# A change to a kernel

A Trainium2 kernel in raw Bass. Each change is traced through the code before it is run; then its result is given, and at the end why.

## The inputs

From the reference program:

~~~python
D_MODEL = 1024
BATCH = 1
SEQ = 2048
DEPTH = 1
CTX_LEN = 256
GRID_W = 64
M_WIDTH = D_MODEL
M_HEADDIM = 64
M_HEADS = M_WIDTH // M_HEADDIM
M_GROUPS = 4
M_HEADS_PER_GROUP = M_HEADS // M_GROUPS
M_STATE = 128
M_XBC = M_WIDTH + 2 * M_GROUPS * M_STATE
M_CONV = 3
M_CHUNK = 128
DT_MIN = 1e-3
DT_MAX = 1e-1
H_WIDTH = D_MODEL
H_ORDER = 2
H_CONV = 3
H_EMB = 33
H_FILTER_HIDDEN = 64
H_DECAY_TARGET = 1e-2
H_FAST_DECAY_PCT = 0.3
H_SLOW_DECAY_PCT = 1.5
NORM_EPS = 1e-6
IN_LAYOUT = (
    ("m_z", M_WIDTH),
    ("m_xbc", M_XBC),
    ("m_dt", 2 * M_HEADS),
    ("h_gate", H_WIDTH),
    ("h_proj", (H_ORDER + 1) * H_WIDTH),
    ("g_m", D_MODEL),
    ("g_h", D_MODEL),
)
ALL_IN_NAMES = ("m_z", "m_xbc", "m_dt", "h_gate", "h_proj", "g_m", "g_h")
IN_TOTAL = M_WIDTH + M_XBC + 2 * M_HEADS + H_WIDTH + (H_ORDER + 1) * H_WIDTH + 2 * D_MODEL
kernel_name = "hybrid_ssd_hyena_gated_prefix_block"
~~~

The reference program's inputs, by name, type and shape:

~~~text
x: float32 [1, 2048, 1024]
c: float32 [1, 1024]
ctx: float32 [1, 256, 1024]
c_ctx: float32 [1024]
ada_w: float32 [1, 1024, 3072]
ada_b: float32 [1, 3072]
norm_w: float32 [1, 1024]
w_in: float32 [1, 1024, 9248]
m_conv_w: float32 [1, 3, 2048]
m_conv_b: float32 [1, 2048]
m_dt_bias: float32 [1, 2, 16]
m_a_log: float32 [1, 2, 16]
m_d: float32 [1, 16]
m_norm_w: float32 [1, 1024]
h_conv_w: float32 [1, 3, 3072]
h_conv_b: float32 [1, 3072]
h_w1: float32 [1, 33, 64]
h_b1: float32 [1, 64]
h_w2: float32 [1, 64, 64]
h_b2: float32 [1, 64]
h_w3: float32 [1, 64, 64]
h_b3: float32 [1, 64]
h_freq: float32 [1, 64]
h_w_out: float32 [1, 64, 4096]
h_bias: float32 [1, 2, 1024]
w_branch_m: float32 [1, 1024, 1024]
w_branch_h: float32 [1, 1024, 1024]
w_out: float32 [1, 1024, 1024]
final_norm_w: float32 [1024]
~~~

## The kernel

This version passes the check below. Parts that the changes do not touch are left out, as marked.

~~~python
from contextlib import ExitStack
from collections import namedtuple
import numpy as np
import concourse.bass as bass
from concourse import mybir
F32 = mybir.dt.float32
F32R = mybir.dt.float32r
ALU = mybir.AluOpType
ACT = mybir.ActivationFunctionType
P = 128
D = 1024
KT = D // P
SEQ = 2048
# ... lines 14 to 17 left out
NCC = CTX // CHUNK
# ... lines 19 to 22 left out
NTAP = 4
KQ = KT // 2
QW = 512
NF = 2 * SEQ
NA = 64
NPL = NA // 2
CB = 256
# ... lines 30 to 32 left out
NBK = D // CB
def banks(ph, n):
    return [ph.ps(f"bank{i}", [P, 512]) for i in range(n)]
# ... lines 36 to 43 left out
    def sb(self, name, shape, dt=F32):
        return self.ctx.enter_context(self.nc.sbuf_tensor(f"{self.tag}_{name}", shape, dt))
    def ps(self, name, shape, dt=F32):
        return self.ctx.enter_context(self.nc.psum_tensor(f"{self.tag}_{name}", shape, dt))
    def sem(self, name):
        self.used.append(self.nc.alloc_semaphore(f"{self.tag}_{name}"))
        return self.used[-1]
    def sems(self, name, n):
        return [self.sem(f"{name}{i}") for i in range(n)]
def phase_modulation(nc, t, keep, rs, hid_s):
    with ExitStack() as ctx:
        ph = Phase(nc, "ada", ctx)
        NH, HW = 2, SEQ // 2
# ... lines 57 to 61 left out
        rows = ph.sb("rows", [2, 2, D])
# ... lines 63 to 72 left out
        ident, ones = ph.sb("ident", [P, P]), ph.sb("ones", [P, P])
# ... lines 74 to 77 left out
        s_mlp, s_deep, s_z, s_arg, s_hid, s_st = (ph.sem(n) for n in ("mlp", "deep", "z_done", "arg_done", "hid_done", "st"))
        s_row, s_rowe, s_cols, s_mod = (ph.sem(n) for n in ("row_mm", "row_out", "cols", "mod"))
        s_x, s_sq, s_ms, s_root, s_rstd = ph.sems("x", 5), ph.sem("sq_done"), ph.sem("ms"), ph.sem("root"), ph.sem("rstd")
# ... lines 81 to 84 left out
        block = ctx.enter_context(nc.Block())
# ... lines 86 to 112 left out
        def _(pool):
            for w in (w1, w2, w3):
                nc.gpsimd.memset(w[:], 0.0).then_inc(s_clear, 1)
            nc.gpsimd.memset(ones[:], 1.0).then_inc(s_clear, 1)
# ... lines 117 to 246 left out
        self.nc, self.mod, self.rows, self.hi, self.lo, self.xb, self.tmp = nc, keep["mod"], rows, hi, lo, xb, tmp
        self.src = t["xT"].rearrange("(k p) t -> k p t", p=P)[:, :, half * 2 * QW:(half + 1) * 2 * QW]
        self.s_x, self.s_scaled, self.s_norm = ph.sems("ox", 2), ph.sem("o_scaled"), ph.sem("o_norm")
# ... lines 250 to 302 left out
        op, src, hi, lo = self.part(k, i)
# ... lines 304 to 309 left out
        op, src, hi, lo = self.part(k, i)
# ... lines 311 to 315 left out
        ph = Phase(nc, "nl", ctx)
# ... lines 317 to 326 left out
        bank = [ph.ps(f"bank{i}", [P, 512]) for i in range(2)]
        s_x, s_xn, s_c = ph.sems("x", 2), ph.sem("xn_done"), ph.sem("c_done")
        s_w, s_mm = ph.sems("w", 4), ph.sem("mm")
        s_taps, s_edge, s_ev, s_tap, s_conv = ph.sem("taps_in"), ph.sem("edge"), ph.sem("ev"), ph.sem("tap"), ph.sem("conv")
        s_res, s_st = ph.sem("res_done"), ph.sems("st", 2)
# ... lines 332 to 334 left out
        block = ctx.enter_context(nc.Block())
# ... lines 336 to 341 left out
            def store(n):
                if n < 2 * KT:
                    sp.wait_ge(s_res, n + 1)
                else:
                    sp.wait_ge(s_ev, NW)
                dst = xbc_c[n * P:(n + 1) * P, :] if n < 2 * KT else dt_c
                sp.dma_start(dst, res[:, n % 2, :]).then_inc(s_st[n % 2], 16)
# ... lines 349 to 371 left out
        def _(pool):
            for k in range(KQ):
                ops.sums(pool, k)
        @block.tensor
        def _(pe):
            for n in range(NW):
                pe.wait_ge(s_w[n % 4], 16 * (n // 4 + 1))
                if n >= 2:
                    pe.wait_ge(s_ev, n - 1)
                out = bank[n % 2][:, 0:CTX]
                for k in range(KT):
                    if n == 0:
                        pe.wait_ge(s_c, k + 1)
                    mm = pe.matmul(out, w[:, n % 4, k * P:(k + 1) * P], c[:, k, :], start=(k == 0), stop=(k == KT - 1))
                mm.then_inc(s_mm, 1)
# ... lines 387 to 454 left out
def phase_in_projection(nc, tag, t, keep, groups, rows, op_hi, op_lo, xbc_c, tok_s, loaded):
    NM = KT + GROUPS
    HW = 2 * QW
# ... lines 458 to 477 left out
        at = [0]
# ... lines 479 to 503 left out
    with ExitStack() as ctx:
        ph = Phase(nc, tag, ctx)
        w, s_w = loaded["w"], loaded["s_w"]
# ... lines 507 to 516 left out
        ident = ph.sb("ident", [P, P])
        bank = [ph.ps(f"bank{b}", [P, QW]) for b in range(4)]
        turned = [ph.ps(f"turned{b}", [P, 512]) for b in range(2)]
        s_sum, s_hi, s_lo, s_mm = ph.sem("sum"), ph.sem("hi"), ph.sem("lo"), ph.sem("mm")
        s_ea, s_ed, s_conv, s_fin, s_st = ph.sem("ev_act"), ph.sem("ev_dve"), ph.sem("conv"), ph.sem("fin"), ph.sems("st", 3)
        s_edge, s_halo, s_taps, s_ident, s_cin = (ph.sem("edge"), ph.sem("halo"), ph.sem("taps_in"), ph.sem("ident_in"),
# ... lines 523 to 529 left out
        block = ctx.enter_context(nc.Block())
# ... lines 531 to 582 left out
        def _(pool):
            for J, job in enumerate(jobs):
# ... lines 585 to 593 left out
                def low(i, src):
                    at = a0[J] + i
# ... lines 596 to 678 left out
        def _(act):
            def split(J, i):
# ... lines 681 to 686 left out
                else:
                    at = {S1: 0, S2: 1, S3: 2, S4: 3}[i]
# ... lines 689 to 693 left out
            def finish(J, m):
                job = jobs[J]
                f = finished(J, m)
                at = order(J).index(m)
# ... lines 698 to 715 left out
            def turned_out(J, m):
                tt = t0[J] + 1 - m
                at = slice(jobs[J].rows[m] * P, (jobs[J].rows[m] + 1) * P)
# ... lines 719 to 780 left out
        def _(dve):
# ... lines 782 to 813 left out
            def conv(J, m, op):
# ... lines 815 to 819 left out
                at = (job.conv + m) * NTAP
# ... lines 821 to 881 left out
def phase_filter_taps(nc, t, keep, tables, hid_s, kern_s):
    NB = SEQ // 512
    with ExitStack() as ctx:
        ph = Phase(nc, "taps", ctx)
# ... lines 886 to 891 left out
        zero = ph.sb("zero", [P, 1])
        res = ph.sb("res", [P, 2, NF])
        ps = [ph.ps(f"ps{i}", [P, 4, 512]) for i in range(2)]
        s_in, s_hid, s_tab = ph.sem("in"), ph.sems("hid_in", 2), ph.sem("tab")
        s_wo, s_win = ph.sems("wo", 2), ph.sem("win")
        s_zero, s_whi, s_ws, s_hi, s_lo = ph.sem("zero"), ph.sem("whi"), ph.sem("ws"), ph.sem("hi"), ph.sem("lo")
        s_tm, s_res, s_fix, s_st = ph.sem("tm"), ph.sem("res"), ph.sem("fix"), ph.sems("st", 2)
        wo_v = t["h_w_out"].rearrange("h (q c) -> h q c", q=4)
        dst = kern_s.rearrange("(o m c) n -> o m c n", o=2, m=KT)
        block = ctx.enter_context(nc.Block())
        @block.sync
        def _(sp):
# ... lines 904 to 908 left out
            for d in range(2):
                for r in range(2):
                    sp.dma_start(hid[r * FH:(r + 1) * FH, d, :], hid_s[d * FH:(d + 1) * FH, :]).then_inc(s_hid[d], 16)
                if d == 0:
                    weights(0)
                    sp.dma_start(trow[:], t["trow"].to_broadcast([P, NF])).then_inc(s_in, 16)
# ... lines 915 to 917 left out
            for m in range(KT):
                for o in range(2):
                    sp.wait_ge(s_fix, 4 * m + 2 * o + 2)
                    sp.dma_start(dst[o, m], res[:, o, :]).then_inc(s_st[o], 16)
                if m + 2 < KT:
                    weights(m + 2)
            for o in range(2):
                sp.wait_ge(s_st[o], 16 * KT)
            sp.wait_ge(s_tab, 16 * len(tables))
        @block.gpsimd
        def _(pool):
            nc.gpsimd.memset(zero[:], 0.0).then_inc(s_zero, 1)
            pool.wait_ge(s_zero, 1)
            for m in range(KT):
                j = m % 2
                pool.wait_ge(s_wo[j], 32 * (m // 2) + 32)
                if m >= 2:
                    pool.wait_ge(s_tm, 4 * (m - 1))
                nc.gpsimd.tensor_tensor(ws[:, j], wo[:, j], zero[:, :, None].to_broadcast([P, 4, P]),
                                        ALU.add).then_inc(s_whi, 1)
                pool.wait_ge(s_whi, m + 1)
                nc.gpsimd.tensor_tensor(ws[FH:P, j], wo[FH:P, j], ws[FH:P, j].bitcast(F32), ALU.subtract).then_inc(s_ws, 1)
                pool.wait_ge(s_ws, m + 1)
        @block.scalar
        def _(act):
            for d in range(2):
                act.wait_ge(s_hid[d], 32)
                nc.scalar.activation(hid_hi[:, d, :], hid[:, d, :], ACT.Copy).then_inc(s_hi, 1)
            act.wait_ge(s_in, 16)
            for m in range(KT):
                if m >= 2:
                    act.wait_ge(s_res, 4 * (m - 1))
                nc.scalar.activation(window[:, m % 2, :], trow[:], ACT.Exp,
                                     scale=keep["par"][:, PAR["delta"] + m:PAR["delta"] + m + 1]).then_inc(s_win, 1)
        @block.tensor
        def _(pe):
            for m in range(KT):
                pe.wait_ge(s_ws, m + 1)
                for o in range(2):
                    for d in range(2):
                        n = 4 * m + 2 * o + d
                        if n < 2:
                            pe.wait_ge(s_lo, n + 1)
                        if n >= 2:
                            pe.wait_ge(s_res, n - 1)
                        for b in range(NB):
                            r = slice(b * 512, (b + 1) * 512)
                            pe.matmul(ps[n % 2][:, b, :], ws[:, m % 2, 2 * d + o, :], hid_hi[:, d, r], start=True,
                                      stop=False)
                            mm = pe.matmul(ps[n % 2][:, b, :], ws[:, m % 2, 2 * d + o, :], hid_lo[:, d, r],
                                           start=False, stop=True)
                        mm.then_inc(s_tm, 1)
        @block.vector
        def _(dve):
            for d in range(2):
                dve.wait_ge(s_hi, d + 1)
                nc.vector.tensor_tensor(hid_lo[:, d, :], hid[:, d, :], hid_hi[:, d, :].bitcast(F32),
                                        ALU.subtract).then_inc(s_lo, 1)
            for m in range(KT):
                dve.wait_ge(s_win, m + 1)
                for o in range(2):
                    if m:
                        dve.wait_ge(s_st[o], 16 * m)
# ... lines 981 to 986 left out
                    at = PAR["h_bias"] + KT * o + m
# ... lines 988 to 993 left out
def phase_filter_spectra(nc, tables, kern_s, spec_s):
# ... lines 995 to 997 left out
    with ExitStack() as ctx:
        ph = Phase(nc, "spec", ctx)
        fk, wf = tables["fk"], tables["wf"]
# ... lines 1001 to 1003 left out
        bank = banks(ph, 8)
        s_ld, s_a, s_ea, s_ev = ph.sems("ld", 4), ph.sem("first"), ph.sem("ev_act"), ph.sem("ev_dve")
        s_b, s_res, s_st = ph.sem("second"), ph.sem("res"), ph.sems("st", 4)
        src = kern_s.rearrange("r (a n) -> (r a) n", n=NA).rearrange("(w g p) n -> w p g n", g=GP, p=P)
        dst = spec_s.rearrange("(w h p a) n -> w h p a n", h=NPL // 2, a=2, p=P)
        block = ctx.enter_context(nc.Block())
        @block.sync
        def _(sp):
            for i in range(NI):
                for c in range(CH):
                    n = CH * i + c
                    if n >= 4:
                        sp.wait_ge(s_a, 2 * (n - 4) + 2)
                    sp.dma_start(xin[:, n % 4], src[i, :, 16 * c:16 * (c + 1), :]).then_inc(s_ld[n % 4], 16)
# ... lines 1018 to 1055 left out
        def _(act):
            for i in range(NI + 1):
                for q in range(16):
                    if i < NI:
                        act.wait_ge(s_a, 16 * i + q + 1)
                        take(nc.scalar.copy, i, q, 0, 0)
                        take(nc.scalar.copy, i, q, 1, 0).then_inc(s_ea, 1)
                    if i > 0:
                        n = 16 * (i - 1) + q
                        act.wait_ge(s_b, n + 1)
                        if n >= 4:
                            act.wait_ge(s_st[n % 4], 16 * (n // 4))
                        nc.scalar.copy(res[:, n % 4].rearrange("p a n -> p (a n)"), bank[4 + n % 4][:]).then_inc(s_res, 1)
                        act.wait_ge(s_res, n + 1)
                        act.dma_start(dst[i - 1, q], res[:, n % 4]).then_inc(s_st[n % 4], 16)
            for r in range(4):
                act.wait_ge(s_st[r], 16 * (16 * NI // 4))
        @block.vector
        def _(dve):
            for i in range(NI):
                for q in range(16):
                    dve.wait_ge(s_a, 16 * i + q + 1)
                    take(nc.vector.tensor_copy, i, q, 0, 1)
# ... lines 1079 to 1162 stand in the diff
                n, (blk, o) = NQ * j + q, convs[j]
                if o == 0 and q % 4 == 0:
                    pe.wait_ge(s_x[blk % 2][q // 4], 16 * (blk // 2 + 1))
                if o == 1 and q == 0:
                    pe.wait_ge(s_gate, 8 * (j - 1))
                if q >= 2:
# ... lines 1169 to 1189 stand in the diff
                n = NR * j + r
                pe.wait_ge(s_tl, NQ * j + 2 * r + 2)
                if n == 0:
                    pe.wait_ge(s_bl, 1)
                if n >= 2:
                    pe.wait_ge(s_gate, n - 1)
# ... lines 1196 to 1223 stand in the diff
                        if j < NV:
                            first(j, 2 * r + e)
                        if j > 0:
                            turn(j - 1, 2 * r + e)
                    if j > 0 and r > 0:
                        last(j - 1, r - 1)
# ... lines 1230 to 1247 stand in the diff
                    if j < NV:
                        act.wait_ge(s_a, NQ * j + q + 1)
                        take(nc.scalar.copy, q, 0, 0)
                        take(nc.scalar.copy, q, 1, 0).then_inc(s_ea, 1)
                    if j > 0:
                        n = NQ * (j - 1) + q
# ... lines 1254 to 1268 stand in the diff
                n = NR * j + r
                blk = convs[j][0]
                c = 4 * j + r // 2
                if r % 2 == 0:
                    dve.wait_ge(s_g[c % 3], 16 * (c // 3 + 1))
# ... lines 1274 to 1287 stand in the diff
                for q in range(NQ):
                    if j < NV:
                        dve.wait_ge(s_a, NQ * j + q + 1)
                        take(nc.vector.tensor_copy, q, 0, 1)
                        take(nc.vector.tensor_copy, q, 1, 1).then_inc(s_ev, 1)
                    if j > 0:
                        turned_low(j - 1, q)
                    if j > 0 and q % 2 == 1 and q > 1:
                        gate(j - 1, q // 2 - 1)
# ... lines 1297 to 1313 stand in the diff
    with ExitStack() as ctx:
        ph = Phase(nc, "dt", ctx)
        raw = ph.sb("raw", [H2, NT * P])
        bias, a_neg = ph.sb("bias", [P, H2]), ph.sb("a", [P, H2])
        x, e, w, m = (ph.sb(n, [P, NT, H2]) for n in ("x", "e", "w", "m"))
        ps = ph.ps("turned", [P, 2, 512])
        sums = [ph.ps(f"sum{i}", [P, 512]) for i in range(6)]
        s_in, s_t, s_v, s_a, s_mm = ph.sem("in"), ph.sem("t"), ph.sem("v"), ph.sem("a"), ph.sem("mm")
        dt, a = ssd["dt"], ph.sb("steps_a", [P, NCC + NCH, 2 * HEADS])
        block = ctx.enter_context(nc.Block())
        @block.sync
        def _(sp):
            sp.dma_start(raw[:, 0:NCC * P], dt_c[0:H2, :]).then_inc(s_in, 16)
            sp.dma_start(raw[:, NCC * P:], dt_s[0:H2, :]).then_inc(s_in, 16)
            sp.dma_start(bias[:], t["m_dt_bias"].to_broadcast([P, H2])).then_inc(s_in, 16)
            sp.dma_start(a_neg[:], t["m_a_log"].to_broadcast([P, H2])).then_inc(s_in, 16)
            for name in ("ident", "masks", "d_row"):
                src = t[name].to_broadcast([P, HEADS]) if name == "d_row" else t[name]
                sp.dma_start(ssd[name][:], src).then_inc(s_in, 16)
        @block.tensor
        def _(pe):
            pe.wait_ge(s_in, 112)
            for c in range(NT):
                mm = pe.transpose(ps[:, c // 16, (c % 16) * H2:(c % 16 + 1) * H2], raw[:, c * P:(c + 1) * P],
                                  ssd["ident"][0:H2, 0:H2])
            mm.then_inc(s_t, 1)
            pe.wait_ge(s_v, LAST_DT)
            for i, (mask, d) in enumerate(((0, 0), (1, 0), (2, 1), (3, 1))):
                mm = pe.matmul(sums[i][:, 0:NT * HEADS], ssd["masks"][:, mask, :],
                               a[:, :, d * HEADS:(d + 1) * HEADS], start=True, stop=True)
            for d in range(2):
                mm = pe.matmul(sums[4 + d][:, 0:NT * HEADS], ssd["masks"][:, 4, :],
                               a[:, :, d * HEADS:(d + 1) * HEADS], start=True, stop=True)
            mm.then_inc(s_mm, 1)
        n_v = [0]
        @block.vector
        def _(dve):
            def step(ins):
                n_v[0] += 1
                ins.then_inc(s_v, 1)
                dve.wait_ge(s_v, n_v[0])
# ... lines 1355 to 1380 left out
            step(nc.vector.tensor_copy(ssd["after"][:], ssd["masks"][:, 1:4:2, :]))
            dve.wait_ge(s_a, 9)
            for d in range(2):
                step(nc.vector.tensor_tensor(ssd["tail"][:, :, d, :], ssd["tail"][:, :, d, :],
                                             dt[:, :, d * HEADS:(d + 1) * HEADS], ALU.mult))
        @block.scalar
        def _(act):
            act.wait_ge(s_in, 112)
            nc.scalar.activation(a_neg[:], a_neg[:], ACT.Exp).then_inc(s_a, 1)
            act.wait_ge(s_v, 4)
            nc.scalar.activation(e[:], w[:], ACT.Exp).then_inc(s_a, 1)
            act.wait_ge(s_a, 2)
            nc.scalar.activation(w[:], e[:], ACT.Ln, bias=1.0).then_inc(s_a, 1)
            act.wait_ge(s_mm, 1)
            for i, (name, d) in enumerate((("edge", 0), ("tail", 0), ("edge", 1), ("tail", 1), ("whole", 0),
                                           ("whole", 1))):
                nc.scalar.activation(ssd[name][:, :, d, :], sums[i][:, 0:NT * HEADS].rearrange("p (c h) -> p c h", h=HEADS),
                                     ACT.Exp).then_inc(s_a, 1)
LAST_DT = 15
def phase_states(nc, t, keep, tok_s, st_s, ssd):
# ... lines 1401 to 1405 left out
    with ExitStack() as ctx:
        ph = Phase(nc, "st", ctx)
# ... lines 1408 to 1412 left out
        ps = [ph.ps(f"s{d}", [P, 2, 512]) for d in range(2)]
        gate = ph.ps("gate", [P, 512])
        s_aw, s_gate, s_gout = ph.sems("aw", 2), ph.sem("gate"), ph.sem("gate_out")
        s_ld, s_wx, s_wa, s_mm = ph.sems("ld", NT), ph.sems("wx", 2), ph.sems("wa", 2), ph.sems("mm", 2)
        s_fade, s_new = ph.sems("fade", 2), ph.sems("new", 2)
        s_st = [ph.sems(f"st{d}", 2) for d in range(2)]
# ... lines 1419 to 1422 left out
        block = ctx.enter_context(nc.Block())
# ... lines 1424 to 1428 left out
        def _(sp):
            for s in range(NT):
                for d in range(2):
                    c = chunk(s, d)
                    if s == 0 or (s >= NCC and s < NCC + NCH // 2):
                        sp.dma_start(xb[:, c, :], src[c]).then_inc(s_ld[c], 16)
                if s in (4, 7):
                    h = s // 7
                    sp.dma_start(aw[:, h], aw_v[:, :, 2 * D + h * 512:2 * D + (h + 1) * 512]).then_inc(s_aw[h], 16)
        @block.tensor
        def _(pe):
            def gates(s):
                for i in range(KT * KT * (s - G0) // GS, KT * KT * (s - G0 + 1) // GS):
# ... lines 1442 to 1446 left out
                    if i == KT * KT - 1:
                        mm.then_inc(s_gate, 1)
# ... lines 1449 to 1461 left out
        def _(pool):
            for s in range(NT):
                for d in range(2):
                    pool.wait_ge(s_new[d], s + 1)
                    nc.gpsimd.tensor_tensor(heads(faded[:, d, :]), heads(state[:, d, s % 2, :]),
                                            ssd["whole"][:, chunk(s, d), d, :, None].to_broadcast([P, HEADS, HD]),
                                            ALU.mult).then_inc(s_fade[d], 1)
        @block.scalar
        def _(act):
# ... lines 1471 to 1481 left out
            for s in range(NT):
                if s + 1 < NT:
                    weigh(s + 1)
                if s >= NCC:
                    for d in range(2):
                        act.wait_ge(s_new[d], s + 1)
                        act.dma_start(dst[d, chunk(s, d) - NCC], state[:, d, s % 2, :]).then_inc(s_st[d][s % 2], 16)
            for d in range(2):
                for q in range(2):
                    act.wait_ge(s_st[d][q], 16 * (NCH // 2))
        @block.vector
        def _(dve):
# ... lines 1494 to 1505 left out
            for s in range(NT):
                if s + 1 < NT:
                    weigh(s + 1)
                for d in range(2):
                    dve.wait_ge(s_mm[d], s + 1)
                    dve.wait_ge(s_fade[d], s + 1)
                    if s >= 3:
                        dve.wait_ge(s_st[d][1 - s % 2], 16 * ((s - 1) // 2))
                    nc.vector.tensor_tensor(state[:, d, 1 - s % 2, :], faded[:, d, :], ps[d][:].rearrange("p a n -> p (a n)"),
                                            ALU.add).then_inc(s_new[d], 1)
            dve.wait_ge(s_gate, 1)
# ... lines 1517 to 1519 left out
def phase_ssd_outputs(nc, t, xbc_s, tok_s, st_s, z_s, g_s, ssd):
    with ExitStack() as ctx:
        ph = Phase(nc, "y", ctx)
# ... lines 1523 to 1548 left out
        block = ctx.enter_context(nc.Block())
        @block.sync
        def _(sp):
# ... lines 1552 to 1555 left out
            for c in range(NCH):
                q, at = c % 2, slice(c * P, (c + 1) * P)
# ... lines 1558 to 1663 left out
        def _(act):
# ... lines 1665 to 1676 left out
            def store(c):
                act.wait_ge(s_res, 2 * c + 2)
                act.dma_start(g_v[:, :, c * P:(c + 1) * P], res[:, c % 2]).then_inc(s_gst[c % 2], 16)
# ... lines 1680 to 1696 left out
        def _(dve):
# ... lines 1698 to 1712 left out
            def incoming(c, u):
                d, b = u // 2, u % 2
                dve.wait_ge(s_offm, 4 * c + u + 1)
                edge = ssd["edge"][:, c + NCC, d, 8 * b:8 * b + 8]
# ... lines 1717 to 1761 left out
def phase_merge_output(nc, t, keep, ym_s, z2_s, hg_s, gates_s, out):
    BW = 512
# ... lines 1764 to 1767 left out
    with ExitStack() as ctx:
        ph = Phase(nc, "mo", ctx)
        w = ph.sb("w", [P, 3, D])
        w_hi, w_lo = ph.sb("w_hi", [P, 3, D], F32R), ph.sb("w_lo", [P, 3, D], F32R)
        hi, lo = ph.sb("hi", [P, 2, KT, BW], F32R), ph.sb("lo", [P, 2, KT, BW], F32R)
        ym = ph.sb("ym", [P, KT, BW])
        zin = ph.sb("zin", [P, 2, 2, BW])
        gin = ph.sb("gin", [P, 4, BW])
        xin = ph.sb("xin", [P, 4, BW])
        mixed = ph.sb("mixed", [P, KT, BW])
        part = ph.sb("part", [P, 2, BW])
# ... lines 1779 to 1785 left out
        ones, ident = ph.sb("ones", [P, P]), ph.sb("ident", [P, P])
        bank = [ph.ps(f"bank{i}", [P, BW]) for i in range(4)]
        ssq = [ph.ps(f"ssq{i}", [P, BW]) for i in range(2)]
        tok = ph.ps("tok", [P, 2, BW])
        s_w, s_whi, s_wlo, s_mm, s_ev = ph.sems("w", 3), ph.sem("whi"), ph.sem("wlo"), ph.sem("mm"), ph.sem("ev")
        s_val, s_hi, s_lo, s_part = ph.sem("val"), ph.sem("hi_done"), ph.sem("lo_done"), ph.sem("part_done")
        s_first, s_ym, s_z, s_g, s_x = ph.sems("first_in", 4), ph.sems("ym_in", 4), ph.sems("z_in", 2), ph.sems("g_in", 4), ph.sems("x_in", 4)
# ... lines 1793 to 1795 left out
        s_fw, s_st = ph.sem("fw_in"), ph.sems("st", 2)
        ym_v, z2_v, hg_v, x_v = (s.rearrange("(k p) t -> p k t", p=P) for s in (ym_s, z2_s, hg_s, t["xT"]))
        g_v = gates_s.rearrange("(b k p) t -> b p k t", b=2, p=P)
        block = ctx.enter_context(nc.Block())
# ... lines 1800 to 1811 left out
        def _(sp):
# ... lines 1813 to 1832 left out
            def load_x(b, k):
                n = KT * b + k
                if n >= 4:
                    sp.wait_ge(s_ev, item((n - 4) // KT, O, (n - 4) % KT) + 1)
                sp.dma_start(xin[:, n % 4, :], x_v[:, k, cols(b)]).then_inc(s_x[n % 4], 16)
# ... lines 1838 to 1931 left out
        def _(act):
# ... lines 1933 to 1967 left out
            def store(b, q):
                n = 4 * b + q
                act.wait_ge(s_res, n + 1)
                act.dma_start(out[n * P:(n + 1) * P, :], res[:, n % 2, :]).then_inc(s_st[n % 2], 16)
# ... lines 1972 to 2000 left out
            for q in range(2):
                act.wait_ge(s_st[q], 16 * 2 * NB)
        @block.vector
        def _(dve):
            def low(b, br, k):
# ... lines 2006 to 2009 left out
                nc.vector.tensor_tensor(lo[:, slot, k, :], src, hi[:, slot, k, :].bitcast(F32), ALU.subtract).then_inc(s_lo, 1)
# ... lines 2011 to 2020 left out
            def m_value(b, k):
                at = PAR["m_norm_w"] + k
# ... lines 2023 to 2029 left out
            def inverse(b, g):
                dve.wait_ge(s_root, b + 1)
                nc.vector.reciprocal(ms[:, g, :], ms[:, g, :]).then_inc(s_rec, 1)
            def gates(s, b, br, j, dst):
                n = 2 * KT * b + KT * br + j
                dve.wait_ge(s_mm, s + 1)
                dve.wait_ge(s_g[n % 4], 16 * (n // 4 + 1))
                return nc.vector.tensor_tensor(dst, bank[s % 4][:], gin[:, n % 4, :], ALU.mult)
            def finish(b, q):
# ... lines 2039 to 2044 left out
                if n >= 2:
                    dve.wait_ge(s_st[n % 2], 16 * (n // 2))
# ... lines 2047 to 2053 left out
            for s, b, br, j in steps():
# ... lines 2055 to 2067 left out
                elif br == M:
                    gates(s, b, br, j, part[:, j % 2, :]).then_inc(s_ev, 1)
# ... lines 2070 to 2072 left out
                    nc.vector.tensor_tensor(mixed[:, j, :], mixed[:, j, :], part[:, j % 2, :], ALU.add).then_inc(s_val, 1)
                    if j == KT - 1:
                        low(b, O, j)
                else:
# ... lines 2077 to 2085 left out
                    dve.wait_ge(s_x[n % 4], 16 * (n // 4 + 1))
# ... lines 2087 to 2103 left out
def layout(inputs):
# ... lines 2105 to 2123 left out
    lo, hi = np.log(f(1e-2)) / f(1.5), np.log(f(1e-2)) / f(0.3)
# ... lines 2125 to 2140 left out
def constants():
# ... lines 2142 to 2149 left out
    back = (SEQ - np.arange(SEQ)) % SEQ
# ... lines 2151 to 2157 left out
    fwd = np.stack([np.cos(ang), -np.sin(ang)], axis=1)
    fwd[:, 1, 0] = sign
    out["fk"] = np.einsum("nak,cd->cnakd", fwd, np.eye(2)).reshape(P, P).astype(f)
    out["fx"] = np.einsum("nak,cd->cnakd", fwd[:NA // 2], np.eye(4)).reshape(P, CB).astype(f)
    inv = np.stack([2 * np.cos(ang), -2 * np.sin(ang)], axis=1)
    inv[:, 0, 0], inv[:, 1, 0] = 1, sign
    out["back"] = np.einsum("nak,cd->ckadn", inv[:NA // 2] / NF, np.eye(4)).reshape(P, 2, P).astype(f)
    n2 = np.arange(NA)[:, None, None]
    k2 = np.arange(NA)[None, None, :]
    th = 2 * np.pi * ((n2 * (k1[None, :, None] + NA * k2)) % NF) / NF
    co, si = np.cos(th), np.sin(th)
    wf = np.stack([np.stack([co, -si]), np.stack([si, co])])
    wi = np.stack([np.stack([co, si]), np.stack([-si, co])])
    h = NA // 2
    e, o = 2 * np.pi * np.arange(NA)[:, None] * NA * np.arange(h) / NF, 2 * np.pi * np.arange(NA)[:, None] * (h + NA * np.arange(h)) / NF
    wf[:, :, :, 0], wi[:, :, :, 0] = 0, 0
    wf[0, 0, :, 0, :h], wf[0, 1, :, 0, :h] = np.cos(e), -np.sin(e)
    wf[0, 1, :, 0, 0] = sign
    wf[1, 0, :, 0, h:], wf[1, 1, :, 0, h:] = np.cos(o), -np.sin(o)
# ... lines 2177 to 2186 stand in the diff
    return out
T_Z, T_XBC = 0, KT
T_DT = T_XBC + 2 * KT
T_HG = T_DT + 1
T_PROJ = T_HG + KT
T_G = T_PROJ + 3 * KT
N_CONV = 5 * KT
def program(nc, t, out):
    def scratch(name, rows, cols):
        return nc.dram_tensor(name, [rows, cols], F32).ap()
# ... lines 2197 to 2206 left out
    spec_s = scratch("spec_s", 2 * NBK * NPL * P, CB)
# ... lines 2208 to 2211 left out
    with ExitStack() as ctx:
        ph = Phase(nc, "keep", ctx)
        keep = {"par": ph.sb("par", [P, NPAR]), "mod": ph.sb("mod", [P, 2, 2, KT]), "gcol": ph.sb("gcol", [P, KT]),
                "silu": ph.sb("silu", [P, KT, 2])}
        with ExitStack() as hctx:
            rows1 = Phase(nc, "rt", hctx).ps("rows", [P, 2, 512])
            with ExitStack() as rctx:
                rows0 = Phase(nc, "rs", rctx).ps("rows", [P, 2, 512])
                rs = {"rows": (rows0, rows1), "ctx": Phase(nc, "rc", hctx).sb("ctx", [P, CTX])}
                phase_modulation(nc, t, keep, rs, hid_s)
                h = Phase(nc, "hl", hctx)
                hi, lo = h.sb("hi", [P, 7, KQ, QW], F32R), h.sb("lo", [P, 7, KQ, QW], F32R)
                loaded = {"w": h.sb("w", [P, 3, D]), "s_w": h.sems("w", 3)}
                phase_norm(nc, t, keep, rs, hi, lo, xbc_c, dt_c, loaded)
            phase_in_projection(nc, "pl", t, keep, [
                (T_XBC, 2 * KT, "conv_silu", xbc_s, 0), (T_DT, 1, "raw", dt_s), (T_PROJ, 3 * KT, "conv", u_s, 2 * KT),
                (T_Z, KT, "silu", z_s), (T_HG, KT, "silu", hg_s), (T_G, 2 * KT, "sigmoid", g_s)], rows1, hi, lo, xbc_c, tok_s, loaded)
        with ExitStack() as tctx:
            tables = hyena_tables(Phase(nc, "tab", tctx))
            phase_filter_taps(nc, t, keep, tables, hid_s, kern_s)
            phase_filter_spectra(nc, tables, kern_s, spec_s)
            phase_long_convs(nc, tables, u_s, z2_s, spec_s)
        with ExitStack() as sctx:
            ssd = ssd_buffers(Phase(nc, "ssd", sctx))
            phase_step_sizes(nc, t, keep, dt_c, dt_s, ssd)
            phase_states(nc, t, keep, tok_s, st_s, ssd)
# ... lines 2238 to 2244 stand in the diff
    NT = NCC + NCH
    ssd = {"dt": ph.sb("dt", [P, NT, 2 * HEADS])}
    ssd.update({n: ph.sb(n, [P, NT, 2, HEADS]) for n in ("edge", "tail", "whole")})
    ssd.update(a_hi=ph.sb("a_hi", [P, NT, 2 * HEADS], F32R), a_lo=ph.sb("a_lo", [P, NT, 2 * HEADS]),
               after=ph.sb("after", [P, 2, P], F32R))
    ssd.update(ident=ph.sb("ident", [P, P]), masks=ph.sb("masks", [P, 5, P]), d_row=ph.sb("d_row", [P, HEADS]))
    return ssd
def kernel(**inputs):
# ... lines 2253 to 2261 left out
    return np.reshape(r.results[0]["out"], (1, SEQ, D))
~~~

## The check

Each version is built for the chip and then run in the instruction-level simulator with its race detector on. The run must end, and the outputs must be finite and agree with the reference within bounds. A version can fail by a data race, a semaphore race, a deadlock, NaN or inf, wrong values, a read of memory that it has not written, or a refusal by the build. The simulator fills memory that was never written with NaN and refuses most reads of bytes that still belong to an earlier tile.

## Change 1, to the kernel above

~~~diff
--- before.py
+++ after.py
@@ -1079,84 +1079,84 @@
                     take(nc.vector.tensor_copy, i, q, 1, 1).then_inc(s_ev, 1)
 def phase_long_convs(nc, tables, u_s, z2_s, spec_s):
     NQ, NR, SLOT = 16, 8, 4
+    NH, LAG, PS = NPL // 2, 3, 4
     with ExitStack() as ctx:
         ph = Phase(nc, "conv", ctx)
-        fx, wf, wi, wj, back, ident = (tables[n] for n in ("fx", "wf", "wi", "wj", "back", "ident"))
+        fx, wf, wv, back, ident = (tables[n] for n in ("fx", "wf", "wv", "back", "ident"))
         x = ph.sb("x", [P, 2, NG, NA])
         gin = ph.sb("gin", [P, 3, 16, NA])
         y = ph.sb("y", [P, NPL, CB])
         v = ph.sb("v", [P, CB, NPL])
-        spec = ph.sb("spec", [P, SLOT, 2, 2, CB])
-        prod = ph.sb("prod", [P, 4, 2, CB])
+        spec = ph.sb("spec", [P, SLOT, 2, CB])
+        edge = ph.sb("edge", [P, 3, CB])
+        prod = ph.sb("prod", [P, PS, 2, 2, CB])
+        both = ph.sb("both", [P, PS, 2, CB])
         turned = ph.sb("turned", [P, 4, 4, 2, NA], F32R)
         turned_lo = ph.sb("turned_lo", [P, 4, 4, 2, NA], F32R)
         back_hi, back_lo = ph.sb("back_hi", [P, 2, P], F32R), ph.sb("back_lo", [P, 2, P], F32R)
-        bank = banks(ph, 8)
+        front = [ph.ps(f"front{b}", [P, 512]) for b in range(2)]
+        inv = ph.ps("inv", [P, 4, 512])
+        extra = [ph.ps(f"extra{b}", [P, 512]) for b in range(2)]
+        ubank = (*extra, *front)
         s_x, s_g, s_k = [ph.sems(f"x{b}", 4) for b in range(2)], ph.sems("gate_in", 3), ph.sems("k", SLOT)
+        s_edge, s_zero = ph.sem("edge_in"), ph.sem("zero")
         s_a, s_ea, s_ev = ph.sem("first"), ph.sem("ev_act"), ph.sem("ev_dve")
-        s_u, s_p, s_v, s_vm = ph.sem("u"), ph.sem("prod"), ph.sem("inv"), ph.sem("inv_out")
+        s_u, s_p, s_w, s_v, s_vm = ph.sem("u"), ph.sem("prod"), ph.sem("both"), ph.sem("inv"), ph.sem("inv_out")
         s_bh, s_bl, s_tl = ph.sem("back_hi"), ph.sem("back_lo"), ph.sem("turned_lo")
         s_t, s_te, s_back, s_gate, s_st = ph.sem("turn"), ph.sem("turned"), ph.sem("back"), ph.sem("gate"), ph.sem("st")
         def samples(s):
             return s.rearrange("r (a n) -> (r a) n", n=NA).rearrange("(w g p) n -> w p g n", g=NG, p=P)
         u_v, z2_v = [samples(u_s[n * D:(n + 1) * D, :]) for n in range(3)], samples(z2_s)
-        spec_v = spec_s.rearrange("(w h r p k) n -> w h p r (k n)", h=NPL // 2, r=2, p=NA, k=2)
+        spec_v = spec_s.rearrange("(w h r p k) n -> w h k p r n", h=NH, r=2, p=NA, k=2)
         convs = [(0, 0), (1, 0), (0, 1), (1, 1), (2, 0), (3, 0), (2, 1), (3, 1)]
         NV = len(convs)
-        ubank = (6, 7, 0, 1)
         block = ctx.enter_context(nc.Block())
+        def plain(j, h):
+            return (NH - 1) * j + h - 1
         @block.sync
         def _(sp):
-            for j, (blk, o) in enumerate(convs):
-                for h in range(NPL // 2):
-                    n = NPL // 2 * j + h
-                    if n >= SLOT:
-                        sp.wait_ge(s_p, 2 * (n - SLOT) + 2)
-                    s = spec_v[o * NBK + blk, h]
-                    to = spec[:, n % SLOT].rearrange("p r k n -> p r (k n)")
-                    sem = s_k[n % SLOT]
-                    sp.dma_start(to[0:NA], s).then_inc(sem, 16)
-                    if h:
-                        sp.dma_start(to[NA:P], s).then_inc(sem, 16)
-                    else:
-                        sp.dma_start(to[NA + 1:P], s[1:NA]).then_inc(sem, 16)
-                        sp.dma_start(to[NA:NA + 1, 0, 0:CB], s[0:1, 1, 0:CB]).then_inc(sem, 16)
-                        sp.dma_start(to[NA:NA + 1, 0, CB:2 * CB], s[0:1, 0, CB:2 * CB]).then_inc(sem, 16)
-                        sp.dma_start(to[NA:NA + 1, 1], s[0:1, 1]).then_inc(sem, 16)
-        @block.gpsimd
-        def _(pool):
             def load_x(blk, c):
-                pool.dma_start(x[:, blk % 2, 16 * c:16 * (c + 1), :], u_v[0][blk, :, 16 * c:16 * (c + 1), :]
-                               ).then_inc(s_x[blk % 2][c], 16)
-            def load_gate(j, c):
-                n = 4 * j + c
-                if n >= 3:
-                    pool.wait_ge(s_gate, 2 * (n - 3) + 2)
-                pool.dma_start(gin[:, n % 3], u_v[1 + convs[j][1]][convs[j][0], :, 16 * c:16 * (c + 1), :]
-                               ).then_inc(s_g[n % 3], 16)
-            def load_paced(j, blk):
-                for c in range(4):
-                    pool.wait_ge(s_p, NPL * j + 8 * c + 4)
-                    load_x(blk, c)
+                sp.dma_start(x[:, blk % 2, 16 * c:16 * (c + 1), :], u_v[0][blk, :, 16 * c:16 * (c + 1), :]
+                             ).then_inc(s_x[blk % 2][c], 16)
+            def load_edge(j, s):
+                if j:
+                    sp.wait_ge(s_p, NH * (j - 1) + 1)
+                else:
+                    sp.wait_ge(s_zero, 1)
+                sp.dma_start(edge[0:NA, 0], s[0, :, 0]).then_inc(s_edge, 16)
+                sp.dma_start(edge[0:1, 1], s[0, 0:1, 1]).then_inc(s_edge, 16)
+                sp.dma_start(edge[1:NA, 1:3], s[0, 1:NA]).then_inc(s_edge, 16)
+                sp.dma_start(edge[NA:P, 0], s[1, :, 0]).then_inc(s_edge, 16)
+                sp.dma_start(edge[NA:P, 1:3], s[1]).then_inc(s_edge, 16)
             for c in range(4):
                 load_x(0, c)
             for j, (blk, o) in enumerate(convs):
-                if j == 0:
-                    load_paced(0, 1)
-                if o == 1:
-                    for c in range(4):
-                        load_gate(j, c)
-                    for c in range(4):
-                        pool.wait_ge(s_gate, 8 * j + 2 * c + 2)
-                        pool.dma_start(z2_v[blk, :, 16 * c:16 * (c + 1), :], x[:, blk % 2, 16 * c:16 * (c + 1), :]
-                                       ).then_inc(s_st, 16)
-                    if blk < 2:
-                        pool.wait_ge(s_st, 64 * (blk + 1))
-                        load_paced(j + 1, blk + 2)
-                else:
-                    for c in range(4):
-                        load_gate(j, c)
-            pool.wait_ge(s_st, 256)
+                for h in range(NH):
+                    s = spec_v[o * NBK + blk, h]
+                    if h == 0:
+                        load_edge(j, s)
+                    else:
+                        m = plain(j, h)
+                        if m >= SLOT:
+                            sp.wait_ge(s_p, NH * ((m - SLOT) // (NH - 1)) + (m - SLOT) % (NH - 1) + 2)
+                        for k in range(2):
+                            sp.dma_start(spec[k * NA:(k + 1) * NA, m % SLOT], s[k]).then_inc(s_k[m % SLOT], 16)
+                    if h % 4 == 3:
+                        if j == 0:
+                            load_x(1, h // 4)
+                        elif convs[j - 1][1] == 1 and convs[j - 1][0] < 2:
+                            sp.wait_ge(s_st, 64 * (convs[j - 1][0] + 1))
+                            load_x(convs[j - 1][0] + 2, h // 4)
+        @block.gpsimd
+        def _(pool):
+            nc.gpsimd.memset(edge[0:1, 2], 0.0).then_inc(s_zero, 1)
+            for n in range(NH * NV):
+                q = n % PS
+                pool.wait_ge(s_p, n + 1)
+                if n >= PS:
+                    pool.wait_ge(s_v, n - PS + 1)
+                nc.gpsimd.tensor_tensor(both[:, q, 0], prod[:, q, 0, 0], prod[:, q, 1, 1], ALU.subtract).then_inc(s_w, 1)
+                nc.gpsimd.tensor_tensor(both[:, q, 1], prod[:, q, 0, 1], prod[:, q, 1, 0], ALU.add).then_inc(s_w, 1)
         @block.tensor
         def _(pe):
             def first(j, q):
@@ -1169,21 +1169,21 @@
                     pe.wait_ge(s_ea, n - 1)
                     pe.wait_ge(s_ev, n - 1)
                 elif j:
-                    pe.wait_ge(s_p, NPL * j)
+                    pe.wait_ge(s_p, NH * j)
                 for s in range(2):
                     g = 4 * q + 2 * s
-                    mm = pe.matmul(bank[q % 2][:, s * CB:(s + 1) * CB],
+                    mm = pe.matmul(front[q % 2][:, s * CB:(s + 1) * CB],
                                    x[:, blk % 2, g:g + 2, :].rearrange("p g n -> p (g n)"), fx[:], start=True, stop=True)
                 mm.then_inc(s_a, 1)
             def turn(j, q):
                 n = NQ * j + q
                 if q == 0:
-                    pe.wait_ge(s_vm, NPL * (j + 1))
+                    pe.wait_ge(s_vm, NH * (j + 1))
                 if q >= 2:
                     pe.wait_ge(s_tl, n - 1)
                 for g in range(4):
                     ch = 16 * q + 4 * g
-                    mm = pe.transpose(bank[2 + q % 2][:, g * P:(g + 1) * P],
+                    mm = pe.transpose(inv[:, q % 2, g * P:(g + 1) * P],
                                       v[:, ch:ch + 4, :].rearrange("p c k -> p (c k)"), ident[:])
                 mm.then_inc(s_t, 1)
             def last(j, r):
@@ -1196,28 +1196,35 @@
                 for part in range(2):
                     at = slice(2 * r % 4, 2 * r % 4 + 2)
                     hi, lo = (b[:, at, :, part, :].rearrange("p a g n -> p (a g) n") for b in (turned, turned_lo))
-                    pe.matmul(bank[4 + r % 2][:], back_hi[:, part, :], hi, start=(part == 0), stop=False)
-                    pe.matmul(bank[4 + r % 2][:], back_hi[:, part, :], lo, start=False, stop=False)
-                    mm = pe.matmul(bank[4 + r % 2][:], back_lo[:, part, :], hi, start=False, stop=(part == 1))
+                    pe.matmul(inv[:, 2 + r % 2, :], back_hi[:, part, :], hi, start=(part == 0), stop=False)
+                    pe.matmul(inv[:, 2 + r % 2, :], back_hi[:, part, :], lo, start=False, stop=False)
+                    mm = pe.matmul(inv[:, 2 + r % 2, :], back_lo[:, part, :], hi, start=False, stop=(part == 1))
                 mm.then_inc(s_back, 1)
-            def forward(j, k):
-                n = NPL * j + k
-                if k == 0:
+            def forward(j, h):
+                if h == 0:
                     pe.wait_ge(s_ea, NQ * (j + 1))
                     pe.wait_ge(s_ev, NQ * (j + 1))
-                if k >= 4:
-                    pe.wait_ge(s_p, n - 3)
-                pe.matmul(bank[ubank[k % 4]][:, 0:CB], wf[:, k, :], y[:, k, :], start=True, stop=True).then_inc(s_u, 1)
-            def inverse(j, k):
-                n = NPL * j + k
-                pe.wait_ge(s_p, n + 1)
-                if k >= 2:
+                if h >= 4:
+                    pe.wait_ge(s_p, NH * j + h - 3)
+                for a in range(2):
+                    for pl in range(2):
+                        mm = pe.matmul(ubank[h % 4][pl * NA:(pl + 1) * NA, a * CB:(a + 1) * CB],
+                                       wf[:, 2 * h + pl, a * NA:(a + 1) * NA], y[:, 2 * h + pl, :], start=True, stop=True)
+                mm.then_inc(s_u, 1)
+            def inverse(j, h):
+                n = NH * j + h
+                if h >= 2:
                     pe.wait_ge(s_vm, n - 1)
                 elif j:
                     pe.wait_ge(s_tl, NQ * j)
-                out = bank[2 + k % 2][:, 0:CB]
-                pe.matmul(out, wi[:, k, :], prod[:, n % 4, 0, :], start=True, stop=False)
-                pe.matmul(out, wj[:, k, :], prod[:, n % 4, 1, :], start=False, stop=True).then_inc(s_v, 1)
+                    if h == 1:
+                        pe.wait_ge(s_gate, NR * j)
+                for a in range(2):
+                    pe.wait_ge(s_w, 2 * n + a + 1)
+                    for pl in range(2):
+                        rows = slice(pl * NA, (pl + 1) * NA)
+                        mm = pe.matmul(inv[:, 2 * (h % 2) + pl, 0:CB], wv[rows, h, a, :], both[rows, n % PS, a, :], start=(a == 0), stop=(a == 1))
+                mm.then_inc(s_v, 1)
             for j in range(NV + 1):
                 for r in range(NR):
                     for e in range(2):
@@ -1230,18 +1237,30 @@
                 if j > 0:
                     last(j - 1, NR - 1)
                 if j < NV:
-                    for k in range(NPL + 2):
-                        if k < NPL:
-                            forward(j, k)
-                        if k >= 2:
-                            inverse(j, k - 2)
+                    for h in range(NH + LAG):
+                        if h < NH:
+                            forward(j, h)
+                        if h >= LAG:
+                            inverse(j, h - LAG)
         def take(eng_op, q, part, g):
             return eng_op(y[part * NA:(part + 1) * NA, :, 16 * q:16 * (q + 1)]
                           .rearrange("p k (s g c) -> p g s k c", g=2, c=4)[:, g],
-                          bank[q % 2][g * NA:(g + 1) * NA, :]
+                          front[q % 2][g * NA:(g + 1) * NA, :]
                           .rearrange("p (s a k c) -> p a s k c", a=2, k=NPL, c=4)[:, part])
         @block.scalar
         def _(act):
+            def load_gate(j, c):
+                n = 4 * j + c
+                if n >= 3:
+                    act.wait_ge(s_gate, 2 * (n - 3) + 2)
+                act.dma_start(gin[:, n % 3], u_v[1 + convs[j][1]][convs[j][0], :, 16 * c:16 * (c + 1), :]
+                              ).then_inc(s_g[n % 3], 16)
+            def store(j, c):
+                blk, o = convs[j]
+                if o == 1:
+                    act.wait_ge(s_gate, 8 * j + 2 * c + 2)
+                    act.dma_start(z2_v[blk, :, 16 * c:16 * (c + 1), :], x[:, blk % 2, 16 * c:16 * (c + 1), :]
+                                  ).then_inc(s_st, 16)
             nc.scalar.activation(back_hi[:], back[:], ACT.Copy).then_inc(s_bh, 1)
             for j in range(NV + 1):
                 for q in range(NQ):
@@ -1254,15 +1273,28 @@
                         act.wait_ge(s_t, n + 1)
                         if n >= 4:
                             act.wait_ge(s_back, n // 2 - 1)
-                        nc.scalar.copy(turned[:, q % 4].rearrange("p g a n -> p (g a n)"), bank[2 + q % 2][:]
+                        nc.scalar.copy(turned[:, q % 4].rearrange("p g a n -> p (g a n)"), inv[:, q % 2, :]
                                        ).then_inc(s_te, 1)
+                        if q == 8:
+                            load_gate(j - 1, 3)
+                        if q in (8, 12):
+                            store(j - 1, q // 4 - 2)
                 if j < NV:
-                    for k in range(NPL):
-                        n = NPL * j + k
-                        if k == 0 and j:
+                    for h in range(NH):
+                        n = NH * j + h
+                        if h == 0 and j:
                             act.wait_ge(s_t, NQ * j)
                         act.wait_ge(s_v, n + 1)
-                        nc.scalar.copy(v[:, :, k], bank[2 + k % 2][:, 0:CB]).then_inc(s_vm, 1)
+                        nc.scalar.copy(v[:, :, 2 * h:2 * h + 2].rearrange("p c k -> p k c"),
+                                       inv[:, 2 * (h % 2):2 * (h % 2) + 2, 0:CB]).then_inc(s_vm, 1)
+                        if j and h < 2:
+                            store(j - 1, 2 + h)
+                        if h == 2:
+                            for c in range(3):
+                                load_gate(j, c)
+            store(NV - 1, 2)
+            store(NV - 1, 3)
+            act.wait_ge(s_st, 256)
         @block.vector
         def _(dve):
             def gate(j, r):
@@ -1274,14 +1306,30 @@
                 dve.wait_ge(s_back, n + 1)
                 at = 8 * (r % 2)
                 nc.vector.tensor_tensor(x[:, blk % 2, 8 * r:8 * (r + 1), :].rearrange("p g n -> p (g n)"),
-                                        bank[4 + r % 2][:], gin[:, c % 3, at:at + 8, :].rearrange("p g n -> p (g n)"),
+                                        inv[:, 2 + r % 2, :], gin[:, c % 3, at:at + 8, :].rearrange("p g n -> p (g n)"),
                                         ALU.mult).then_inc(s_gate, 1)
             def turned_low(j, q):
                 n = NQ * j + q
                 dve.wait_ge(s_te, n + 1)
-                nc.vector.tensor_tensor(turned_lo[:, q % 4].rearrange("p g a n -> p (g a n)"), bank[2 + q % 2][:],
+                nc.vector.tensor_tensor(turned_lo[:, q % 4].rearrange("p g a n -> p (g a n)"), inv[:, q % 2, :],
                                         turned[:, q % 4].rearrange("p g a n -> p (g a n)").bitcast(F32), ALU.subtract
                                         ).then_inc(s_tl, 1)
+            def product(j, h):
+                n = NH * j + h
+                u = ubank[h % 4][:].rearrange("p (a c) -> p a c", a=2)
+                dve.wait_ge(s_u, n + 1)
+                if n >= PS:
+                    dve.wait_ge(s_w, 2 * (n - PS) + 2)
+                if h == 0:
+                    dve.wait_ge(s_edge, 80 * (j + 1))
+                    nc.vector.tensor_tensor(prod[:, n % PS, 0], u, edge[:, 0:2], ALU.mult)
+                    nc.vector.tensor_tensor(prod[:, n % PS, 1], u, edge[:, 2:3].to_broadcast([P, 2, CB]), ALU.mult
+                                            ).then_inc(s_p, 1)
+                    return
+                m = plain(j, h)
+                dve.wait_ge(s_k[m % SLOT], 32 * (m // SLOT + 1))
+                nc.vector.tensor_tensor(prod[:, n % PS], u[:, None].to_broadcast([P, 2, 2, CB]),
+                                        spec[:, m % SLOT, :, None].to_broadcast([P, 2, 2, CB]), ALU.mult).then_inc(s_p, 1)
             dve.wait_ge(s_bh, 1)
             nc.vector.tensor_tensor(back_lo[:], back[:], back_hi[:].bitcast(F32), ALU.subtract).then_inc(s_bl, 1)
             for j in range(NV + 1):
@@ -1297,17 +1345,8 @@
                 if j > 0:
                     gate(j - 1, NR - 1)
                 if j < NV:
-                    blk, o = convs[j]
-                    for k in range(NPL):
-                        n = NPL * j + k
-                        dve.wait_ge(s_u, n + 1)
-                        if k % 2 == 0:
-                            h = n // 2
-                            dve.wait_ge(s_k[h % SLOT], 32 * (h // SLOT + 1) + (48 * (j + 1) if h % SLOT == 0 else 0))
-                        if n >= 4:
-                            dve.wait_ge(s_v, n - 3)
-                        nc.vector.tensor_tensor(prod[:, n % 4], bank[ubank[k % 4]][:, None, 0:CB].to_broadcast([P, 2, CB]),
-                                                spec[:, n // 2 % SLOT, :, k % 2], ALU.mult).then_inc(s_p, 1)
+                    for h in range(NH):
+                        product(j, h)
 def phase_step_sizes(nc, t, keep, dt_c, dt_s, ssd):
     NT = NCC + NCH
     H2 = 2 * HEADS
@@ -2177,10 +2216,8 @@
     wi[0, 0, :, 0, :h], wi[1, 0, :, 0, :h] = 2 * np.cos(e), -2 * np.sin(e)
     wi[0, 1, :, 0, h:], wi[1, 1, :, 0, h:] = 2 * np.cos(o), -2 * np.sin(o)
     wi[0, 0, :, 0, 0], wi[1, 0, :, 0, 0] = 1, sign
-    wj = np.stack([wi[1], -wi[0]])
-    wj[:, :, :, 0, 0] = 0
     out["wf"] = wf.transpose(0, 2, 3, 1, 4).reshape(P, NPL, P).astype(f)
-    out["wi"], out["wj"] = (m.transpose(0, 4, 3, 1, 2).reshape(P, NPL, P).astype(f) for m in (wi, wj))
+    out["wv"] = wi.reshape(2, 2, NA, NPL // 2, 2, NA).transpose(4, 5, 3, 0, 1, 2).reshape(P, NPL // 2, 2, P).astype(f)
     out["ident"] = np.eye(P, dtype=f)
     r, c = np.arange(P)[:, None], np.arange(P)[None, :]
     out["masks"] = np.stack([r <= c, r > c, r >= c, r < c, r >= 0 * c], axis=1).astype(f)
@@ -2238,7 +2275,7 @@
             phase_ssd_outputs(nc, t, xbc_s, tok_s, st_s, z_s, ym_s, ssd)
         phase_merge_output(nc, t, keep, ym_s, z2_s, hg_s, g_s, out)
 def hyena_tables(ph):
-    tables = {n: ph.sb(n, [P, NPL, P]) for n in ("wf", "wi", "wj")}
+    tables = {"wf": ph.sb("wf", [P, NPL, P]), "wv": ph.sb("wv", [P, NPL // 2, 2, P])}
     tables.update(fk=ph.sb("fk", [P, P]), fx=ph.sb("fx", [P, CB]), back=ph.sb("back", [P, 2, P]), ident=ph.sb("ident", [P, P]))
     return tables
 def ssd_buffers(ph):
~~~

### Trace

**Step 1. Hunks in order.**
- Setup: NH=16, LAG=3, PS=4. `spec` becomes [P,4,2,256], `prod` [P,4,2,2,256]; `edge` and `both` are new. PSUM becomes `front`×2, `inv` with four banks and `extra`×2. `s_edge`, `s_zero`, `s_w` are new and `spec_v` is re-cut.
- sync: takes the x loads, edge loads and plane-pair loads. gpsimd: one memset, then subtract and add into `both`.
- tensor: `first`, `turn`, `last` renamed onto new banks; `forward` and `inverse` work on plane pairs.
- scalar: takes gate loads and z2 stores, and copies two planes per trip. vector: `product`.
- constants and tables: `wi`,`wj` become `wv`.

**Step 2. Space.** PSUM is 2+4+2 = 8 banks, exactly the memory. In SBUF, spec −8 KiB, prod +8, both +8, edge +3, tables −16: a net fall of 5 KiB.

**Step 3. Is the arithmetic the same?** Forward writes part `a` of plane 2h+pl to rows pl·64 and columns a·256. A plain product gives prod[r,a] = u[a]·spec[r]. The pool forms `prod 0,0 − prod 1,1` = u0s0 − u1s1 and `prod 0,1 + prod 1,0` = u1s0 + u0s1. The removed `wj = [wi[1], -wi[0]]` applied just that rotation.

`wi` has axes (in, out, n2, k1, k2). The reshape to (2,2,64,16,2,64) and transpose (4,5,3,0,1,2) gives (pl,k2,h,in,out,n2), so `wv[rows, h, a, :]` carries in-part a on rows pl·64+k2. That matches `both[rows, n % PS, a, :]`.

**Step 4. The packed bin.** The old code multiplied the imaginary slot of plane 0, bin 0 by the r=1 value, and zeroed wj there. Now edge column 0 is r0 everywhere. Column 1 is r1 at partition 0 and r0 elsewhere; column 2 is r1, with 0 at partition 0 by the memset. At partition 0, both = (u0·r0, u1·r1), the same result. The five DMAs and the memset cover 128×3 rows: column 0 by 0:64 and 64:128; column 1 by 0:1, 1:64, 64:128; column 2 by the memset, 1:64 and 64:128. No byte stays unwritten.

**Step 5. Edge ordering.** The memset reaches vector through `s_zero`, then sync's `wait_ge(s_zero, 1)`, its DMAs and `s_edge`. Vector waits 80·(j+1) for five increments of 16. Reload j waits `s_p` 16(j−1)+1, after the h=0 product of j−1, which had itself waited 80·j. Increments of two trips cannot mix.

**Step 6. Spec ring.** m = 15j+h−1. For m=4 the wait is 0+0+2 = 2: product n=1 used m=0, so s_p=2. For m=19 (j=1, h=5): m−4=15, giving 16+0+2 = 18, and m=15 is n=17. For m=59: 55 gives 48+10+2 = 60, and m=55 is n=59. Two DMAs make 32 per use, as `32 * (m // SLOT + 1)` asks.

**Step 7. prod and both rings.** Vector at n=4 waits s_w 2, both pool reads of slot 0. Pool at n=4 waits s_v 1, the inverse that read `both` slot 0. Inverse waits 2n+1 and 2n+2, and each Q7 core runs its own instructions in order, so the counts name the right halves. In h=0 the first of two products has no increment; it writes a separate half, and the VectorE queue is strict FIFO, so `s_p` on the second follows it.

**Step 8. PSUM front and extra.** Forward h=0 waits all takes of the conv, so `front` is free at h=2,3. At h=4 it waits 16j+1, the product that read bank h=0. `first(j,0)` and `first(j,1)` wait `s_p` 16j, covering h=14,15 of the previous conv and extra's h=12,13. The four matmuls of a forward use different quadrants or start and stop at once, so a cleared bit harms no partial sum.

**Step 9. PSUM inv.** Can row tiles meet in one bank? The Trainium skill's PSUM page warns that different row tiles of TensorE must not write one bank together. Inverse pl=0 goes to banks 0 or 2 and pl=1 to 1 or 3; the index `2 * (h % 2) + pl` separates them. Each bank holds one accumulation group, begun at a=0 and ended at a=1.

At h=0 the wait `s_tl` 16j frees banks 0,1. At h=1, `s_gate` 8j frees banks 2,3. From h=2, `s_vm` n−1 is the copy of h−2. `turn(j,0)` waits s_vm 16(j+1), so all inverse banks are drained, and `last` follows it on the same queue. While scalar copies banks 0,1 the tensor engine writes 2,3. The last gate reads bank 3, and inverse h=0 writes 0,1. No two engines share a bank.

**Step 10. x, its loads and stores.** Sync at j=3, h=3 waits s_st 64. These are conv 2's stores: scalar issues c=0,1 at q=8,12 and c=2,3 after h=0,1 of conv 3. Does this lock? Those copies need products 0 and 1, whose edge and m=45 loads were issued before h=3. No cycle. Block 2 lands before conv 4 through `s_x` 32. j=4 waits 128 likewise for block 3.

The 64 wait repeats at h=7, 11, 15; could conv 3's stores meet it? The first wait already saw all four DMAs, and conv 3's first store needs block 2 data loaded after that. Total is 4·4·16 = 256, the last wait on scalar.

**Step 11. Gate loads on scalar.** At q=8 of trip j, `load_gate(j - 1, 3)` waits 8(j−1)+2, gates 0 and 1. Those run on vector at q=3 and q=5, after `last` 0 and 1, needing copies only up to q=5. Scalar has passed them. `store(…,1)` at q=12 waits gate 3, vector's q=9, also passed. Loads c=0..2 at h=2 wait at most 8j. For the last conv, gates 5 to 7 are served by c=2,3 and the trailing stores wait 62 and 64.

**Step 12. PE pacing.** forward(h) waits product h−4; that product waits `both` h−8, which waits inverse h−12. With LAG 3, inverse h−4 has been issued before forward(h). No loop closes. Scalar at h=0 waits s_t 16j, protecting `v`.

**Step 13. Operand legality.** Product takes one PSUM and one SBUF input. Its widest pattern has three free dimensions, consistent with the three 3-D patterns of the tensor-tensor layout. The pool touches only SBUF. Row bases are 0 and 64, output bases 0 and 64. The scalar copy spans two banks, which the Trainium skill's advanced page allows for reads. The loading of `wv` into its table, and how `kernel` declares its four-dimensional input, are in lines left out; its total size equals the buffer's.

**Step 14. Weighing.** No fault came out of any ring, bank or count. The riskiest new access is inverse h=1 writing banks 2,3, which gates read, closed by `pe.wait_ge(s_gate, NR * j)`. The residue is the unseen table declaration and the three-dimensional broadcast operand. The forecast is a pass.

Verdict before the run: it passes the check (chance of passing: 86 in 100).

### Result

The version passed the check.

## Why change 1 passed

A near version failed with a data race:

~~~text
PsumBankConflict: PSUM bank conflict (core 0): Activation READ(conv_inv) and the earlier PE WRITE(conv_inv) both use PSUM bank 2, partitions 0-31, and nothing orders them: the earlier instruction is PE instruction #7691 and engine Activation is only synchronized with PE instructions through #7686.
Prior Instruction I-20635 :  PE Matmult wait:S[conv_both]>=3 out=[dt.float32@conv_inv_set+256:[[1024, 128], [1, 256]]] in=[dt.float32@conv_both_set+512:[[2048, 64], [1, 256]], dt.float32@tab_wv_set+256:[[4096, 64], [1, 128]]] start_tensor_calc=True stop_tensor_calc=False tile_size=(64, 128) tile_position=(0, 0) 
[cut]
~~~

From that version to this one (the hunks that bear on the fault; 2 others are left out):

~~~diff
--- before.py
+++ after.py
@@ -1096,6 +1096,5 @@
         back_hi, back_lo = ph.sb("back_hi", [P, 2, P], F32R), ph.sb("back_lo", [P, 2, P], F32R)
         front = [ph.ps(f"front{b}", [P, 512]) for b in range(2)]
-        inv = ph.ps("inv", [P, 2, 512])
-        tail = [ph.ps(f"tail{b}", [P, 512]) for b in range(2)]
+        inv = ph.ps("inv", [P, 4, 512])
         extra = [ph.ps(f"extra{b}", [P, 512]) for b in range(2)]
         ubank = (*extra, *front)
@@ -1219,10 +1218,11 @@
                 elif j:
                     pe.wait_ge(s_tl, NQ * j)
-                at = slice(n % 2 * CB, (n % 2 + 1) * CB)
+                    if h == 1:
+                        pe.wait_ge(s_gate, NR * j)
                 for a in range(2):
                     pe.wait_ge(s_w, 2 * n + a + 1)
                     for pl in range(2):
                         rows = slice(pl * NA, (pl + 1) * NA)
-                        mm = pe.matmul(inv[:, pl, at], wv[rows, h, a, :], both[rows, n % PS, a, :], start=(a == 0), stop=(a == 1))
+                        mm = pe.matmul(inv[:, 2 * (h % 2) + pl, 0:CB], wv[rows, h, a, :], both[rows, n % PS, a, :], start=(a == 0), stop=(a == 1))
                 mm.then_inc(s_v, 1)
             for j in range(NV + 1):
@@ -1286,6 +1286,6 @@
                             act.wait_ge(s_t, NQ * j)
                         act.wait_ge(s_v, n + 1)
-                        at = slice(n % 2 * CB, (n % 2 + 1) * CB)
-                        nc.scalar.copy(v[:, :, 2 * h:2 * h + 2].rearrange("p c k -> p k c"), inv[:, :, at]).then_inc(s_vm, 1)
+                        nc.scalar.copy(v[:, :, 2 * h:2 * h + 2].rearrange("p c k -> p k c"),
+                                       inv[:, 2 * (h % 2):2 * (h % 2) + 2, 0:CB]).then_inc(s_vm, 1)
                         if j and h < 2:
                             store(j - 1, 2 + h)
~~~

The place that could most easily break is consecutive inverses on PE overlapping Activation's copy-out. In the near version `inv` had two banks, and `at = slice(n % 2 * CB, (n % 2 + 1) * CB)` put alternate inverses in two halves of the same banks. Its message fits n=1 of conv 0: `conv_both>=3` is 2·1+0+1, and output offset 256 is the second half. Activation, synchronized only through #7686, likely was copying n=0 after `act.wait_ge(s_v, n + 1)`; its full operand line is cut. Disjoint columns do not help: the PSUM page's rule, which the message applies, is by bank and 32-partition quadrant.

Here `inv[:, 2 * (h % 2) + pl, 0:CB]` sends odd h to banks 2,3 of `inv` and even h to 0,1, and the copy reads the matching pair. From h=2 on, PE returns to a pair only after `pe.wait_ge(s_vm, n - 1)`, meaning the copy of n−2 is done.

Banks 2,3 also carry what `last` writes and `gate` reads. For j>0, h=1 waits `pe.wait_ge(s_gate, NR * j)`, all 8j gates; h=0 waits `s_tl` 16j for banks 0,1. In the other direction `turn` at q=0 waits `s_vm` 16(j+1), and `last` follows on PE. No run of this four-bank layout without the `s_gate` wait is shown; the near version lacked the wait, but its diff declares separate `tail` banks.

On a chip. No chip run of this version is shown, and a pass in the simulator leaves that open.

The trace in hindsight. Step 9 decided it: it separated the bank pairs by h%2, closed reuse with `s_vm`, and closed banks 2,3 with `s_gate`; the near run's conflict is exactly the overlap it ruled out.

One detail of step 11 is incomplete: "gates 5 to 7 are served by c=2,3" is true but leaves out gate 4. With `c = 4 * j + r // 2`, c=2,3 serve gates 4 to 7. The waits it gives, 62 and 64, are right, so nothing else moves.

Step 13 rested on left-out lines for the loading and declaration of `wv`. The pass settles that doubt and the build's acceptance of the broadcast operand.

To carry over. When a PSUM double buffer is rearranged, check that the half being written and the half being read lie in different banks or 32-partition quadrants, not merely different columns, and that any other user of the added banks is waited for before the first write.
